# A change to a kernel

A Trainium2 kernel in raw Bass. Each change is traced through the code before it is run; then its result is given, and at the end why.

## The inputs

From the reference program:

~~~python
D_MODEL = 2048
BATCH = 1
SEQ = 256
DEPTH = 1
DEC_BATCH = 8
DEC_SEQ = 1
PAST_LEN = 256
PAGE_SIZE = 128
MIX_WIDTH = D_MODEL
ATT_WIDTH = MIX_WIDTH // 2
CONV_WIDTH = MIX_WIDTH - ATT_WIDTH
V_DIM = 128
N_ATT_HEADS = ATT_WIDTH // V_DIM
QK_HALF = V_DIM // 2
QK_DIM = 2 * QK_HALF
CONV_K = 3
N_GROUPS = 4
EXPERTS_PER_GROUP = 8
N_EXPERTS = N_GROUPS * EXPERTS_PER_GROUP
TOP_K = 2
D_EXPERT = D_MODEL // 4
MOE_BLOCK = 128
Q_BLOCK = 128
EPS = 1e-6
IN_COLS = 3 * ATT_WIDTH + 3 * CONV_WIDTH
kernel_name = "hybrid_diffattn_shortconv_hiermoe_step"
_drawn_inputs = setup_inputs
def setup_inputs(seed: int = 0) -> dict:
    key = jax.random.key(seed)
    ks = jax.random.split(key, 26)
    f32 = jnp.float32
    def nrm(k, shape, scale):
        return jax.random.normal(k, shape, f32) * scale
    n_pages = PAST_LEN // PAGE_SIZE
    n_used = DEC_BATCH * n_pages
    n_pool = n_used + max(1, n_used // 4)
    page_table = jax.random.permutation(ks[5], n_pool)[:n_used].reshape(DEC_BATCH, n_pages).astype(jnp.int32)
    return {
        "x_prompt": nrm(ks[0], (BATCH, SEQ, D_MODEL), 1.0),
        "x_sample": nrm(ks[1], (DEC_BATCH, DEC_SEQ, D_MODEL), 1.0),
        "cache_k": nrm(ks[2], (DEPTH, n_pool, PAGE_SIZE, N_ATT_HEADS, QK_DIM), 1.0),
        "cache_v": nrm(ks[3], (DEPTH, n_pool, PAGE_SIZE, N_ATT_HEADS, V_DIM), 1.0),
        "state_conv": nrm(ks[4], (DEPTH, DEC_BATCH, CONV_K - 1, CONV_WIDTH), 1.0),
        "page_table": page_table,
        "norm_mix": 1.0 + nrm(ks[6], (DEPTH, D_MODEL), 0.02),
        "w_in": nrm(ks[7], (DEPTH, D_MODEL, IN_COLS), D_MODEL ** -0.5),
        "g_q": 1.0 + nrm(ks[8], (DEPTH, QK_HALF), 0.02),
        "g_k": 1.0 + nrm(ks[9], (DEPTH, QK_HALF), 0.02),
        "lam_q1": nrm(ks[10], (DEPTH, QK_HALF), 0.1),
        "lam_k1": nrm(ks[11], (DEPTH, QK_HALF), 0.1),
        "lam_q2": nrm(ks[12], (DEPTH, QK_HALF), 0.1),
        "lam_k2": nrm(ks[13], (DEPTH, QK_HALF), 0.1),
        "g_sub": 1.0 + nrm(ks[14], (DEPTH, V_DIM), 0.02),
        "conv_w": nrm(ks[15], (DEPTH, CONV_K, CONV_WIDTH), CONV_K ** -0.5),
        "w_out": nrm(ks[16], (DEPTH, MIX_WIDTH, D_MODEL), MIX_WIDTH ** -0.5),
        "norm_ffn": 1.0 + nrm(ks[17], (DEPTH, D_MODEL), 0.02),
        "w_router_group": nrm(ks[18], (DEPTH, D_MODEL, N_GROUPS), D_MODEL ** -0.5),
        "b_router_group": nrm(ks[19], (DEPTH, N_GROUPS), 0.01),
        "w_router_expert": nrm(ks[20], (DEPTH, D_MODEL, N_EXPERTS), D_MODEL ** -0.5),
        "b_router_expert": nrm(ks[21], (DEPTH, N_EXPERTS), 0.01),
        "w_gate": nrm(ks[22], (DEPTH, N_EXPERTS, D_MODEL, D_EXPERT), D_MODEL ** -0.5),
        "w_up": nrm(ks[23], (DEPTH, N_EXPERTS, D_MODEL, D_EXPERT), D_MODEL ** -0.5),
        "w_down": nrm(ks[24], (DEPTH, N_EXPERTS, D_EXPERT, D_MODEL), D_EXPERT ** -0.5),
    }
def setup_inputs(seed=0):
    import zlib
    import numpy as np
    out = dict(_drawn_inputs(seed))
    spreads = {}
    factors = {'g_q': 3.228,
     'lam_q1': 5.193,
     'g_sub': 8.403,
     'b_router_group': 4.504,
     'b_router_expert': 26.83,
     'norm_ffn': 4.018}
    for name, (base, spread) in spreads.items():
        noise = np.random.default_rng([zlib.crc32(name.encode()), seed]).standard_normal(out[name].shape)
        drawn = base * np.exp(spread * noise) if base else spread * noise
        out[name] = __import__('jax').numpy.asarray(drawn.astype(out[name].dtype))
    for name, factor in factors.items():
        out[name] = (out[name] * factor).astype(out[name].dtype)
    return out
~~~

## The kernel

This version passes the check below. Parts that the changes do not touch are left out, as marked.

~~~python
from contextlib import ExitStack
import concourse.bass as bass
from concourse import mybir
F32 = mybir.dt.float32
I32 = mybir.dt.int32
ALU = mybir.AluOpType
ACT = mybir.ActivationFunctionType
AX = mybir.AxisListType
P = 128
D = 2048
KT = D // P
SEQ = 256
NB = 8
T = SEQ + NB
TT = 3
H = 8
HD = 128
HALF = HD // 2
ATT = H * HD
CONV = D - ATT
CT = CONV // P
PAST = 256
PAGE = 128
NPG = PAST // PAGE
GROUPS = 4
EPG = 8
NE = GROUPS * EPG
F = D // 4
FC = F // P
EPS = 1e-6
LAM_INIT = 0.8 - 0.6
FAR = -1e30
SLOTS = 8
UNIT = 4096
UC = UNIT // KT
TPU = UC // P
EG = 4
C = P // EG
NG = NE // EG
PASS_SLOTS = NE * C
MAXPASS = -(-T // C)
UPE = 6
UPG = UPE * EG
RG = 8
RE = RG + NE
FRONT = ([("q", u) for u in range(4)] + [("k", u) for u in range(4)] + [("v", u) for u in range(4)]
# ... lines 47 to 51 left out
NFRONT = len(FRONT)
COLUMN = {"q": 0, "k": ATT, "v": 2 * ATT, "B": 3 * ATT, "C": 3 * ATT + CONV, "X": 3 * ATT + 2 * CONV}
TILES = ([("q", h) for h in range(H)] + [("k", h) for h in range(H)] + [("v", h) for h in range(H)]
         + [(c, i) for i in range(CT) for c in "CXB"] + [("W", j) for j in range(KT)])
TILE_AT = {t: n for n, t in enumerate(TILES)}
BCX = 3 * H
PAGES_AT = [3, 3, 3, 3, 2, 2, 0, 0]
PAGES_BY = [sum(PAGES_AT[:i]) for i in range(CT + 1)]
NPAGES = NB * NPG
NIN = BCX + 3 * CT
HEAD0 = 2 * H + 2
SAMPLE0 = HEAD0 + 3 * H
PPU = 4
CONSTS = [("ident", P), ("ones", P), ("fold", C), ("blk", P), ("sel", H * NB), ("dist", SEQ), ("kpos", PAST),
          ("slope", 1), ("neg_c1", 1), ("c0", 1), ("valid", TT), ("kth", MAXPASS), ("eps", 1)]
CONST_AT, _n = {}, 0
for _name, _w in CONSTS:
    CONST_AT[_name] = (_n, _n + _w)
    _n += _w
NCONST = _n
LATE = [("iota", P), ("tri", P), ("base", NE), ("pad", 512 - 2 * P - NE)]
LATE_AT, _n = {}, 0
for _name, _w in LATE:
    LATE_AT[_name] = (_n, _n + _w)
    _n += _w
SLOPES = [2.0 ** (-8.0 * (h + 1) / H) for h in range(H)]
class Steps:
    def __init__(self, eng, sem):
        self.eng, self.sem, self.n, self.base = eng, sem, 0, 0
    def add(self, ins):
        ins.then_inc(self.sem, 1)
        self.n += 1
    def wait(self):
        self.eng.wait_ge(self.sem, self.base + self.n)
    def do(self, ins):
        self.add(ins)
        self.wait()
def build(nc, ins, outs):
    ctx = ExitStack()
    with ctx:
        def sb(name, shape, dt=F32):
            return ctx.enter_context(nc.sbuf_tensor(name, shape, dt))
        def sem(name):
            return ctx.enter_context(nc.semaphore(name))
        ring = sb("ring", [P, SLOTS, UNIT])
        xa = sb("xa", [P, TT, D])
        bc = sb("bc", [P, 2 * KT * T])
        cat = sb("cat", [P, KT, T])
        consts = sb("consts", [P, NCONST])
        small = sb("small", [P, 544])
        gains = sb("gains", [P, KT])
        pages = sb("pages", [1, NPAGES], I32)
        npass_sb = sb("npass_sb", [1, 1], I32)
        xT_dram = nc.dram_tensor("xT_scratch", [P, 2, KT, P], F32).ap()
        qrows_dram = nc.dram_tensor("qrows_scratch", [NB, ATT], F32).ap()
        bank = [ctx.enter_context(nc.psum_tensor(f"bank{i}", [P, 512], F32)) for i in range(8)]
        def const(name):
            a, b = CONST_AT[name]
            return consts[:, a:b]
        late0 = CONST_AT["dist"][0]
        def late(name):
            a, b = LATE_AT[name]
            return consts[:, late0 + a:late0 + b]
        ident = const("ident")
        hT = bc[:, 0:KT * T].rearrange("p (k t) -> p k t", t=T)
        qkT = bc[:, KT * T:].rearrange("p (k t) -> p k t", t=T)
        vrow = xa[:, 0, :].rearrange("p (t c) -> p t c", t=2)
        qrows = xa[0:NB, 0, 0:ATT]
        tmp = xa[:, 1:3, :].rearrange("p a n -> p (a n)")
        prob = tmp[:, 0:768]
        qz = tmp[:, 768:1280].rearrange("p (c q) -> p c q", c=2)
        osq = tmp[:, 1296:1552]
        ord_ = tmp[:, 1560:1816]
        sq = [tmp[:, 1296 + T * i:1296 + T * i + T] for i in range(2)]
        diff = tmp[:, 1824:2208]
# ... lines 127 to 141 left out
        def piece(n):
            o[0] += n
            return small[:, o[0] - n:o[0]]
        rawT = piece(3 * CT + 2 * KT)
        convwT = rawT[:, 0:3 * CT]
        gffnT = rawT[:, 3 * CT:3 * CT + KT]
        prevT = piece(NB * 2 * CT)
# ... lines 149 to 161 left out
        gmix = rawT[:, 3 * CT + KT:]
        gffn = gains[:, :]
        rawrows = ring[:, SLOTS - 1, 0:256]
# ... lines 165 to 167 left out
        spread = ring[:, SLOTS - 2, D:D + TT * P].rearrange("p (t c) -> p t c", t=TT)
        rstdB = ring[:, SLOTS - 3, D:D + T]
# ... lines 170 to 188 left out
        def rt(n):
            o[0] += n
            return catf[:, D + o[0] - n:D + o[0]].rearrange("p (t e) -> p t e", t=TT)
# ... lines 192 to 198 left out
        both = bothf[:, 0:TT * NE].rearrange("p (t e) -> p t e", t=TT)
# ... lines 200 to 208 left out
        pos1, pos2, w1, w2 = (route[:, TT * i:TT * i + TT] for i in range(4))
        slot_full = [sem(f"slot_full{i}") for i in range(SLOTS)]
        x_in = [sem(f"x_in{i}") for i in range(TT)]
        consts_in = sem("consts_in")
        vecs_in = sem("vecs_in")
        late_in = sem("late_in")
        wr_in = sem("wr_in")
        wr_zero = sem("wr_zero")
        pages_in = sem("pages_in")
        x2_zero = sem("x2_zero")
        x_clear = sem("x_clear")
        raw_T = sem("raw_T")
        raw_copied = sem("raw_copied")
        sums1_dve = sem("sums1_dve")
        sums1 = sem("sums1")
        spread_ready = sem("spread_ready")
        factors = sem("factors")
        factors_ready = sem("factors_ready")
        xT_even = sem("xT_even")
        xT_odd = sem("xT_odd")
        xT_stored = sem("xT_stored")
        xT_in = [sem("xT_in0"), sem("xT_in1")]
        xsT_ready = sem("xsT_ready")
        sqrt1 = sem("sqrt1")
        h_T = sem("h_T")
        h_ready = sem("h_ready")
        tile_done = sem("tile_done")
        squared = sem("squared")
        summed = sem("summed")
        rooted = sem("rooted")
        qk_ready = sem("qk_ready")
        v_copied = sem("v_copied")
        rows_T = sem("rows_T")
        rows_out = sem("rows_out")
        v_rows = sem("v_rows")
        q_stored = sem("q_stored")
        stored = [sem("stored0"), sem("stored1")]
        c_copied = sem("c_copied")
# ... lines 247 to 317 left out
        def slot_of(n):
            return n % SLOTS
# ... lines 320 to 324 left out
        def arrived(eng, unit):
            s, value = front_at[unit]
            eng.wait_ge(slot_full[s], value)
        def used_wait(eng, n):
            kind, u = FRONT[n]
            if kind == "KP":
                eng.wait_ge(page_sum, PPU * (u + 1))
            elif kind == "QB":
                eng.wait_ge(page_mul, 8 * (u + 1))
            elif kind == "VP":
                eng.wait_ge(s_pv, u + 1)
            else:
                eng.wait_ge(tile_done, TILE_AT[(kind, TPU * u + TPU - 1)] + 1)
        block = ctx.enter_context(nc.Block())
        @block.sync
        def _(sp):
# ... lines 341 to 343 left out
            for t in range(2):
                sp.dma_start(xa[:, t, :], xp[t]).then_inc(x_in[t], 16)
            sp.dma_start(pages[:, :], ins["page_table"].rearrange("(o b) g -> o (b g)", o=1)).then_inc(pages_in, 16)
            n_vecs = [0]
            def vec(dst, src):
                sp.dma_start(dst, src).then_inc(vecs_in, 16)
                n_vecs[0] += 1
            vec(rawrows[3 * CT + KT:3 * CT + 2 * KT, 0:P], ins["norm_mix"].rearrange("l (k p) -> (l k) p", p=P))
# ... lines 352 to 361 left out
            assert n_vecs[0] == VECS
            sp.wait_ge(vecs_in, VECS * 16)
            sp.wait_ge(consts_in, 16)
            for n, (kind, u) in enumerate(FRONT):
                s = slot_of(n)
                if n == SLOTS - 3:
                    sp.wait_ge(h_ready, KT)
                    sp.wait_ge(act_step, 1)
                if n >= SLOTS:
# ... lines 371 to 395 left out
            def expert_used(m, it):
                j, i = divmod(m, UPE)
                if i % 2 == 0:
                    sp.wait_ge(unit_used, it * (3 * EG) + (3 * j + i // 2 + 1))
                else:
                    sp.wait_ge((g_done, u_done, down_done)[i // 2], it * EG + (j + 1))
            def group(g, it):
                for j in range(EG):
                    for i in range(UPE):
                        m = j * UPE + i
                        s = slot_of(NFRONT + m)
                        src = (wg, wg, wu, wu, wd, wd)[i]
                        expert_used(m - SLOTS, it)
                        sp.dma_start(ring[:, s, :], src[bass.ds(g, 1), :, j, (i % 2) * UNIT:(i % 2 + 1) * UNIT]
                                     .rearrange("o p n -> p (o n)")).then_inc(slot_full[s], 16)
# ... lines 411 to 430 left out
            sp.wait_ge(mix_added[2], last)
            sp.dma_start(outs["y_sample"].rearrange("b o d -> b (o d)"), xa[0:NB, 2, :]).then_inc(y_stored, 16)
            y = outs["y_prompt"].rearrange("o (t p) d -> (o t) p d", p=P)
            sp.wait_ge(mix_added[0], last)
            sp.dma_start(y[0], xa[:, 0, :]).then_inc(y_stored, 16)
            for half in range(2):
                cols = slice(half * (D // 2), (half + 1) * (D // 2))
                sp.wait_ge(mix_added[1], last + 2 * half)
                sp.dma_start(y[1][:, cols], xa[:, 1, cols]).then_inc(y_stored, 16)
            sp.wait_ge(y_stored, 64)
            sp.wait_ge(state_stored, 16)
            sp.wait_ge(stored[0], STORED[0] + 16)
            sp.wait_ge(stored[1], STORED[1] + 16 * NB)
        @block.tensor
        def _(pe):
            pe.wait_ge(consts_in, 16)
            for t in range(TT):
                pe.wait_ge(x_in[t], 16)
            for k in range(KT):
                if k >= 4:
                    pe.wait_ge((xT_even, xT_odd)[k % 2], (k - 4) // 2 + 1)
                for t in range(TT):
                    m = pe.transpose(bank[3 + k % 4][:, P * t:P * t + P], xa[:, t, k * P:(k + 1) * P], ident)
                m.then_inc(h_T, 1)
            pe.wait_ge(vecs_in, VECS * 16)
            nr = 3 * CT + 2 * KT
            pe.transpose(bank[7][:, 0:nr], rawrows[0:nr, 0:P], ident[0:nr, 0:nr])
            pe.transpose(bank[7][:, P:2 * P], rawrows[:, P:2 * P], ident).then_inc(raw_T, 1)
            pe.wait_ge(spread_ready, 1)
            for t in range(TT):
                w = P if t < 2 else NB
                m = pe.matmul(bank[2][:, t * P:t * P + w], const("ones"), spread[:, t, 0:w], start=True, stop=True)
            m.then_inc(factors, 1)
            def bank_free(n):
                if n < 3:
                    if n == 2:
                        pe.wait_ge(factors_ready, 1)
                    return
                kind, i = TILES[n - 3]
                s, value = {"q": (qk_ready, i + 1), "k": (qk_ready, H + i + 1), "v": (v_copied, i + 1),
                            "C": (c_copied, i + 1), "X": (u_ready, i + 1), "B": (conv_ready, i + 1),
                            "W": (y_copied, i + 1)}[kind]
                pe.wait_ge(s, value)
            def tile(n):
                kind, i = TILES[n]
                unit = (kind, i // TPU)
                arrived(pe, unit)
                bank_free(n)
                w = ring[:, front_at[unit][0], :].rearrange("p (k c) -> p k c", k=KT)
                order = range(KT)
                src = hT
                if kind == "W":
                    order = [*range(H, KT), *range(H)]
                    src = cat
                for n_k, k in enumerate(order):
                    if n == 0:
                        pe.wait_ge(h_ready, k + 1)
                    if kind == "W" and n_k == 0 and i == 0:
                        pe.wait_ge(conv_ready, CT)
                    if kind == "W" and n_k == H and i == 0:
                        pe.wait_ge(o_ready, H + 1)
# ... lines 492 to 494 left out
            def half_sums(t):
                pe.wait_ge(squared, t + 1)
                if t >= 1:
                    pe.wait_ge(rooted, t)
                pe.matmul(bank[3][:, 0:T], const("blk"), sq[t % 2], start=True, stop=True).then_inc(summed, 1)
            def rows(t):
                src = qkT[:, t, :] if t < 2 * H else vT[t % 2]
                if t < 2 * H:
                    pe.wait_ge(qk_ready, t + 1)
                else:
                    pe.wait_ge(v_copied, t - 2 * H + 1)
                if t >= 1:
                    pe.wait_ge(rows_out, t)
                if t >= H:
                    for i in range(2):
                        pe.transpose(bank[4][:, i * P:i * P + P], src[:, i * P:i * P + P], ident)
                pe.transpose(bank[4][0:NB, 2 * P:3 * P], src[:, SEQ:T], ident).then_inc(rows_T, 1)
            def head_sums(h):
                pe.wait_ge(o_squared, h + 1)
                if h >= 1:
                    pe.wait_ge(o_rooted, h)
                pe.matmul(bank[3][:, 0:SEQ], const("ones"), osq, start=True, stop=True).then_inc(o_summed, 1)
            def head_scores(h):
                pe.wait_ge(qz_ready, h + 1)
                if h >= 1:
                    pe.wait_ge(biased, h)
                for c in range(2):
                    pe.matmul(bank[5][:, c * SEQ:(c + 1) * SEQ], qz[:, c, P:SEQ], qkT[:, H + h, 0:SEQ],
                              start=True, stop=True)
                for c in range(2):
                    m = pe.matmul(bank[6][:, c * P:(c + 1) * P], qz[:, c, 0:P], qkT[:, H + h, 0:P],
                                  start=True, stop=True)
                m.then_inc(scores, 1)
            def head_turn(h):
                pe.wait_ge(diffed, h + 1)
                if h >= 1:
                    pe.wait_ge(o_ready, h)
                pe.transpose(bank[7][:, 0:P], diff[:, 2 * P:3 * P], ident)
                pe.transpose(bank[7][:, P:2 * P], diff[:, 0:P], ident)
                pe.transpose(bank[7][:, 2 * P:3 * P], diff[:, P:2 * P], ident).then_inc(diff_T, 1)
            def head_pv(h):
                pe.wait_ge(diffT_copied, h + 1)
                pe.wait_ge(v_rows, h + 1)
                pe.matmul(bank[7][:, 0:SEQ], vrow[:, 0, h * HD:(h + 1) * HD], diffT[:, 0:SEQ], start=True, stop=False)
                pe.matmul(bank[7][:, P:SEQ], vrow[:, 1, h * HD:(h + 1) * HD], diffT[:, SEQ:SEQ + P],
                          start=False, stop=True).then_inc(pv, 1)
            def sample_rows():
                pe.wait_ge(page_sum, NPAGES)
                pe.wait_ge(biased, H)
                for g in range(NPG):
                    pe.transpose(bank[5][:, g * PAGE:(g + 1) * PAGE],
                                 keysc[:, g, :, :, :].rearrange("p c h b -> p (c h b)"), ident)
                pe.wait_ge(self_ready, 1)
                pe.matmul(bank[6][:, 0:1], selfqk, const("ones")[:, 0:1], start=True, stop=True).then_inc(s_T, 1)
            def sample_keys():
                pe.wait_ge(s_probs, 1)
                for g in range(NPG):
                    pe.matmul(bank[6][:, g * H * NB:(g + 1) * H * NB], rowsc[:, g * PAGE:(g + 1) * PAGE], const("sel"),
                              start=True, stop=True)
                pe.matmul(bank[6][:, 2 * H * NB:3 * H * NB], const("ones"), selfsel, start=True, stop=True).then_inc(s_pair, 1)
            def sample_pv():
                pe.wait_ge(s_pair_copied, 2)
# ... lines 557 to 569 left out
            def sample_pick():
                pe.wait_ge(s_pv_copied, 2)
                pe.wait_ge(o_rooted, H)
                pick = ident.rearrange("p (j r h) -> p h r j", j=4, h=H)
                for h in range(H):
                    m = pe.matmul(bank[3][:, h * NB:(h + 1) * NB], pvrows[:, h * HD:(h + 1) * HD],
                                  pick[:, h, 0:2, :], start=True, stop=True)
                m.then_inc(s_picked, 1)
            def sample_sums():
                pe.wait_ge(o_squared, H + 1)
                pe.matmul(bank[4][:, 0:H * NB], const("ones"), osq[:, 0:H * NB], start=True, stop=True).then_inc(o_summed, 1)
            for n in range(NIN):
                tile(n)
# ... lines 583 to 601 left out
            pe.wait_ge(stash_ready, 1)
            pe.transpose(bank[5][0:(2 + NB) * CT, 0:P], stash, ident).then_inc(stash_T, 1)
            def y_turn(j):
                pe.wait_ge(y_copied, j + 1)
# ... lines 606 to 639 left out
            with pe.Fori(0, npass) as r:
                with pe.Fori(0, NG) as g:
                    it = r * NG + g
                    def weights(j, i):
                        m = j * UPE + i
                        s = slot_of(NFRONT + m)
                        before = sum(slot_of(NFRONT + x) == s for x in range(m + 1))
                        pe.wait_ge(slot_full[s], it * (16 * UPG // SLOTS) + (front_total[s] + 16 * before))
                        return ring[:, s, :]
                    def unit_products(j, b, i):
                        w = weights(j, 2 * b + i).rearrange("p (k f) -> p k f", f=F)
                        for k in range(8):
                            c = k % 4
                            m = pe.matmul(bank[b][c * C:(c + 1) * C, :], xeT[:, 8 * i + k, j * C:(j + 1) * C], w[:, k, :],
                                          start=i == 0 and k < 4, stop=i == 1 and k >= 4, skip_group_check=True)
                        m.then_inc((unit_used, (g_done, u_done)[b])[i], 1)
# ... lines 656 to 706 left out
                    for c in range(8):
# ... lines 708 to 711 left out
                            pe.wait_ge(mix_added[2], it * 4 + 4)
                        else:
                            pe.wait_ge(mix_added[(c - 2) // 4], it * 4 + ((c - 2) % 4 + (3 if c >= 6 else 1)))
                        pe.matmul(bank[7 - c % 2][:, :], gateT[:, t, :], ye[:, n * 512:(n + 1) * 512],
                                  start=True, stop=True).then_inc(mixed, 1)
        @block.scalar
        def _(act):
            A = nc.scalar.activation
            act.dma_start(consts[:, :], ins["consts"]).then_inc(consts_in, 16)
            act.wait_ge(x_in[0], 16)
            A(sqjunk, xa[:, 0, :], ACT.Square, accum_out=ssum[:, 0:1]).then_inc(sums1, 1)
            act.wait_ge(x_in[2], 16)
            act.wait_ge(sums1, 1)
            A(sqjunk, xa[:, 2, :], ACT.Square, accum_out=ssum[:, 2:3]).then_inc(sums1, 1)
            act.wait_ge(consts_in, 16)
            act.wait_ge(sums1, 2)
            act.wait_ge(sums1_dve, 1)
            A(srstd[:, 0:TT], ssum[:, 0:TT], ACT.Sqrt, bias=const("eps"), scale=1.0 / D).then_inc(sqrt1, 1)
            for k in range(0, KT, 2):
                act.wait_ge(h_T, k + 1)
                A(cat[:, k, :], bank[3 + k % 4][:, 0:T], ACT.Copy).then_inc(xT_even, 1)
            act.wait_ge(raw_T, 1)
            A(rawT, bank[7][:, 0:3 * CT + 2 * KT], ACT.Copy)
            A(prevT, bank[7][:, P:2 * P], ACT.Copy).then_inc(raw_copied, 1)
            act.wait_ge(xT_odd, KT // 2)
            act.wait_ge(xT_even, KT // 2)
            for t in range(2):
                act.dma_start(xT_dram[:, t], cat[:, :, t * P:(t + 1) * P]).then_inc(xT_stored, 16)
            act.wait_ge(act_step, 1)
            A(lamv[:, 0:2], lamv[:, 0:2], ACT.Exp).then_inc(act_step, 1)
            n_stored = [0, 0]
            def square(t):
                act.wait_ge(tile_done, t + 1)
                if t >= 2:
                    act.wait_ge(summed, t - 1)
                A(sq[t % 2], bank[t % 3][:, 0:T], ACT.Square).then_inc(squared, 1)
            def root(t):
                act.wait_ge(summed, t + 1)
                if t >= 2:
                    act.wait_ge(qk_ready, t - 1)
                A(rstd[t % 2], bank[3][:, 0:T], ACT.Sqrt, bias=const("eps")).then_inc(rooted, 1)
            def copy_v(h):
                t = 2 * H + h
                act.wait_ge(tile_done, t + 1)
                if h >= 2:
                    act.wait_ge(rows_T, t - 1)
                A(vT[t % 2], bank[t % 3][:, 0:T], ACT.Copy)
                A(vTs[:, h * NB:(h + 1) * NB], bank[t % 3][:, SEQ:T], ACT.Copy).then_inc(v_copied, 1)
            def rows_outgoing(t):
                stage, s = kvstage[t % 2], stored[t % 2]
                cols = slice((t % H) * HD, (t % H + 1) * HD)
                act.wait_ge(rows_T, t + 1)
                if t < H:
                    A(qrows[:, cols], bank[4][0:NB, 2 * P:3 * P], ACT.Copy).then_inc(rows_out, 1)
                    if t == H - 1:
                        act.wait_ge(rows_out, H)
# ... lines 768 to 776 left out
                if t >= 2 * H:
                    A(vrow[:, :, cols], bank[4][:, 0:2 * P].rearrange("p (t c) -> p t c", t=2), ACT.Copy).then_inc(v_rows, 1)
                else:
                    A(stage[:, 0:2 * P], bank[4][:, 0:2 * P], ACT.Copy)
                A(stage[0:NB, 2 * P:3 * P], bank[4][0:NB, 2 * P:3 * P], ACT.Copy).then_inc(rows_out, 1)
                act.wait_ge(rows_out, t + 1)
                name = "k" if t < 2 * H else "v"
# ... lines 784 to 791 left out
            def head_root(h, cols=SEQ):
                act.wait_ge(o_summed, h + 1)
                if h >= 1:
                    act.wait_ge(o_ready, h)
                A(ord_[:, 0:cols], bank[3 if h < H else 4][:, 0:cols], ACT.Sqrt, bias=const("eps"), scale=1.0 / HD).then_inc(o_rooted, 1)
            for n in range(NIN):
                if n < 2 * H:
# ... lines 799 to 801 left out
                elif (n - BCX) % 3 == 0:
                    i = (n - BCX) // 3
                    act.wait_ge(tile_done, n + 1)
                    if i >= 1:
                        act.wait_ge(u_ready, i)
                    A(ctmp, bank[n % 3][:, 0:T], ACT.Copy).then_inc(c_copied, 1)
                if 1 <= n <= 2 * H:
                    root(n - 1)
# ... lines 810 to 819 left out
                if stage == 1 and 0 <= h < H:
                    act.wait_ge(diff_T, h + 1)
                    A(diffT, bank[7][:, 0:3 * P], ACT.Copy).then_inc(diffT_copied, 1)
                if stage == 2 and 0 <= h < H:
                    act.wait_ge(pv, h + 1)
# ... lines 825 to 838 left out
            act.wait_ge(stash_T, 1)
            A(outrows[0:(2 + NB) * CT, :], bank[5][0:(2 + NB) * CT, 0:P], ACT.Copy).then_inc(stash_out, 1)
            act.wait_ge(stash_out, 1)
            act.dma_start(outs["conv_prompt"].rearrange("l o r (i p) -> (l o r i) p", p=P), outrows[0:2 * CT, :]
                          ).then_inc(stored[0], 16)
            for b in range(NB):
                act.dma_start(outs["conv_sample"].rearrange("l b r (i p) -> (l b) r i p", p=P)[b, 1],
                              outrows[(2 + b) * CT:(3 + b) * CT, :]).then_inc(stored[1], 16)
            def row_squares(j):
                act.wait_ge(y_added, j + 1)
                if j >= 1:
                    act.wait_ge(sums2, j)
                for t in range(TT):
                    ins_ = A(junk_act[t], xa[:, t, j * P:(j + 1) * P], ACT.Square, accum_out=ssq[:, t, j:j + 1])
                ins_.then_inc(sums2, 1)
# ... lines 854 to 856 left out
            act.wait_ge(y_T, KT)
            A(logitsT, bank[6][0:RE, 0:T], ACT.Copy).then_inc(logits_copied, 1)
            row_squares(KT - 1)
            act.wait_ge(ssq_sum, 1)
            act.wait_ge(stored[0], STORED[0] + 16)
            act.wait_ge(stored[1], STORED[1] + 16 * NB)
            A(srstd[:, 0:TT], ssum[:, 0:TT], ACT.Sqrt, bias=const("eps"), scale=1.0 / D).then_inc(sqrt2, 1)
            act.wait_ge(gex_ready, 1)
            A(gex, gex, ACT.Exp).then_inc(gexed, 1)
# ... lines 866 to 868 left out
            with act.Fori(0, npass) as r:
                with act.Fori(0, NG) as g:
                    it = r * NG + g
                    act.wait_ge(gate_T, it + 1)
                    A(gateT, bank[3][:, 0:TT * P].rearrange("p (t s) -> p t s", t=TT), ACT.Copy).then_inc(gateT_copied, 1)
                    for j in range(EG):
                        act.wait_ge(g_done, it * EG + (j + 1))
                        A(g_sb, bank[0][:, :], ACT.Copy).then_inc(g_copied, 1)
                        act.wait_ge(folded, it * EG + (j + 1))
                        A(actT, bank[3][:, 0:P].rearrange("p (c s) -> p c s", c=FC), ACT.Silu).then_inc(silu_done, 1)
                        act.wait_ge(down_done, it * EG + (j + 1))
                        for n in range(2):
                            A(ye[j * C:(j + 1) * C, n * 512:(n + 1) * 512], bank[2][n * C:(n + 1) * C, :], ACT.Copy
                              ).then_inc(ye_act, 1)
        @block.vector
        def _(dve):
            V = nc.vector
            st = Steps(dve, dve_step)
            dve.wait_ge(x_in[1], 16)
            V.tensor_tensor_reduce(sqjunk2, xa[:, 1, :], xa[:, 1, :], 1.0, 0.0, ALU.mult, ALU.add, ssum[:, 1:2]
                                   ).then_inc(sums1_dve, 1)
            for k in range(1, KT, 2):
                dve.wait_ge(h_T, k + 1)
                V.tensor_copy(cat[:, k, :], bank[3 + k % 4][:, 0:T]).then_inc(xT_odd, 1)
            dve.wait_ge(sqrt1, 1)
            st.do(V.reciprocal(srstd[:, 0:TT], srstd[:, 0:TT]))
            for t in range(TT):
                ins_ = V.tensor_scalar(spread[:, t, :], ident, srstd[:, t:t + 1], None, ALU.mult)
            ins_.then_inc(spread_ready, 1)
            dve.wait_ge(factors, 1)
            V.tensor_copy(rstdB, bank[2][:, 0:T]).then_inc(factors_ready, 1)
            dve.wait_ge(factors_ready, 1)
            dve.wait_ge(raw_copied, 1)
            dve.wait_ge(xT_even, KT // 2)
            dve.wait_ge(xT_odd, KT // 2)
            for k in range(KT):
                V.scalar_tensor_tensor(hT[:, k, :], cat[:, k, :], gmix[:, k:k + 1], rstdB, ALU.mult, ALU.mult).then_inc(h_ready, 1)
            V.tensor_copy(xsT, cat[:, :, SEQ:T]).then_inc(xsT_ready, 1)
            for i in range(2):
                st.do(V.tensor_tensor_reduce(lamprod, lamraw[:, 2 * i * HALF:(2 * i + 1) * HALF],
                                             lamraw[:, (2 * i + 1) * HALF:(2 * i + 2) * HALF], 1.0, 0.0,
                                             ALU.mult, ALU.add, lamv[:, i:i + 1]))
            V.tensor_scalar(gqk[:, 0:1], gqk[:, 0:1], HALF ** -0.5, None, ALU.mult).then_inc(act_step, 1)
            st.add(V.tensor_scalar(gsub[:, 1:2], gsub[:, 0:1], 1.0 - LAM_INIT, None, ALU.mult))
            dve.wait_ge(act_step, 2)
            st.do(V.tensor_tensor(lamv[:, 2:3], lamv[:, 0:1], lamv[:, 1:2], ALU.subtract))
            st.do(V.tensor_scalar(lamv[:, 2:3], lamv[:, 2:3], LAM_INIT, None, ALU.add))
            st.do(V.tensor_scalar(lamv[:, 3:4], lamv[:, 2:3], -1.0, None, ALU.mult))
            st.do(V.tensor_tensor(lamv[:, 0:1], lamv[:, 2:3], const("neg_c1"), ALU.mult))
            st.do(V.tensor_tensor(lamv[:, 0:1], lamv[:, 0:1], const("c0"), ALU.add))
            def normalise(t):
                r = rstd[t % 2]
                dve.wait_ge(rooted, t + 1)
                st.do(V.reciprocal(r, r))
                V.scalar_tensor_tensor(qkT[:, t, :], bank[t % 3][:, 0:T], gqk[:, t // H:t // H + 1], r,
                                       ALU.mult, ALU.mult).then_inc(qk_ready, 1)
            prev = prevT.rearrange("p (b j i) -> p b j i", b=NB, j=2)
            out = stash.rearrange("p (r i) -> p r i", i=CT)
            def page(j):
                b, g = divmod(j, NPG)
                dve.wait_ge(page_mul, j + 1)
                s, _ = front_at[("KP", j // PPU)]
                src = ring[:, s, (j % PPU) * ATT:(j % PPU + 1) * ATT].rearrange("p (h c d) -> p h c d", h=H, c=2)
                V.tensor_reduce(keysc[:, g, :, :, b].rearrange("p c h -> p h c"), src, AX.X, ALU.add).then_inc(page_sum, 1)
            def head_out(h):
                dve.wait_ge(o_rooted, h + 1)
                st.do(V.reciprocal(ord_, ord_))
                V.scalar_tensor_tensor(cat[:, h, 0:SEQ], bank[7][:, 0:SEQ], gsub[:, 1:2], ord_, ALU.mult, ALU.mult
                                       ).then_inc(o_ready, 1)
            def bias_scores(i):
                dve.wait_ge(scores, i + 1)
                for c in range(2):
                    st.add(V.scalar_tensor_tensor(prob[:, c * SEQ:(c + 1) * SEQ], const("dist"), SLOPES[i],
                                                  bank[5][:, c * SEQ:(c + 1) * SEQ], ALU.mult, ALU.add))
                for c in range(2):
                    st.add(V.scalar_tensor_tensor(prob[:, 512 + c * P:512 + (c + 1) * P], const("dist")[:, P:2 * P], SLOPES[i],
                                                  bank[6][:, c * P:(c + 1) * P], ALU.mult, ALU.add))
                st.wait()
                st.do(V.tensor_reduce(nmax[:, 0:2], prob[:, 0:512].rearrange("p (c k) -> p c k", c=2), AX.X, ALU.max, negate=True))
                V.tensor_reduce(nmax[:, 2:4], prob[:, 512:768].rearrange("p (c k) -> p c k", c=2), AX.X, ALU.max, negate=True
                                ).then_inc(biased, 1)
            def difference(i):
                dve.wait_ge(exped, 4 * (i + 1))
                if i >= 1:
                    dve.wait_ge(diff_T, i)
                st.do(V.reciprocal(rsum, esum))
                st.do(V.tensor_scalar(rsum[:, 1:2], rsum[:, 1:2], lamv[:, 3:4], None, ALU.mult))
                st.do(V.tensor_scalar(rsum[:, 3:4], rsum[:, 3:4], lamv[:, 3:4], None, ALU.mult))
                st.add(V.tensor_scalar(diff[:, 0:256], prob[:, 0:256], rsum[:, 0:1], None, ALU.mult))
                st.do(V.tensor_scalar(diff[:, 256:384], prob[:, 512:640], rsum[:, 2:3], None, ALU.mult))
                st.add(V.scalar_tensor_tensor(diff[:, 0:256], prob[:, 256:512], rsum[:, 1:2], diff[:, 0:256], ALU.mult, ALU.add))
                V.scalar_tensor_tensor(diff[:, 256:384], prob[:, 640:768], rsum[:, 3:4], diff[:, 256:384], ALU.mult, ALU.add
                                       ).then_inc(diffed, 1)
# ... lines 962 to 974 left out
            def conv_output(i):
                n = BCX + 3 * i + 2
                dve.wait_ge(tile_done, n + 1)
                if i == 3:
                    for x in range(2):
                        dve.wait_ge(stored[x], STORED[x])
                V.tensor_tensor(cat[:, CT + i, :], conv, bank[n % 3][:, 0:T], ALU.mult).then_inc(conv_ready, 1)
            def self_scores():
                st.do(V.memset(selfqk, 0.0))
                for c in range(2):
                    q = slice(c * HALF, (c + 1) * HALF)
                    ins_ = V.tensor_tensor(selfqk[q, c * H * NB:(c + 1) * H * NB].rearrange("p (h b) -> p h b", h=H),
                                           qkT[q, 0:H, SEQ:T], qkT[q, H:2 * H, SEQ:T], ALU.mult)
                    if c == 0:
                        st.do(ins_)
                    else:
                        ins_.then_inc(self_ready, 1)
            def sample_max():
                dve.wait_ge(s_T, 1)
                st.add(V.scalar_tensor_tensor(rowsc[:, 0:PAST], const("kpos"), const("slope"), bank[5][:, 0:PAST], ALU.mult, ALU.add))
                st.do(V.tensor_copy(rowsc[:, PAST:PAST + 1], bank[6][:, 0:1]))
                V.tensor_reduce(nmax[:, 0:1], rowsc, AX.X, ALU.max, negate=True).then_inc(s_biased, 1)
                dve.wait_ge(s_exped, 1)
                st.do(V.reciprocal(rsum[:, 0:1], esum[:, 0:1]))
                st.do(V.tensor_tensor(rsum[:, 0:1], rsum[:, 0:1], lamv[:, 0:1], ALU.mult))
                st.do(V.tensor_scalar(rowsc, rowsc, rsum[:, 0:1], None, ALU.mult))
                V.tensor_scalar(selfsel, const("sel"), rowsc[:, PAST:PAST + 1], None, ALU.mult).then_inc(s_probs, 1)
                st.do(V.memset(pairw, 0.0))
            def sample_weights():
                dve.wait_ge(s_pair, 1)
                st.add(V.tensor_tensor(selfsel, bank[6][:, 2 * H * NB:3 * H * NB], vTs, ALU.mult))
                w = bank[6][:, 0:2 * H * NB].rearrange("p (g h b) -> p g h b", g=NPG, h=H)
                for r in range(2):
                    V.tensor_copy(pairw[:, :, 4 * r:4 * r + 4, r * H:(r + 1) * H].rearrange("p g b h -> p g h b"),
                                  w[:, :, :, 4 * r:4 * r + 4]).then_inc(s_pair_copied, 1)
            def sample_copy():
                for x in range(2):
                    dve.wait_ge(stored[x], STORED[x])
                dve.wait_ge(s_pv, NB // 2)
                for half in range(2):
                    V.tensor_copy(pvrows[:, half * 512:(half + 1) * 512], bank[4 + half][:, :]).then_inc(s_pv_copied, 1)
            def sample_whole():
                dve.wait_ge(s_picked, 1)
                st.wait()
                V.tensor_tensor(osamp[:, 0:H * NB], selfsel, bank[3][:, 0:H * NB], ALU.add).then_inc(s_whole, 1)
            for n in range(NIN):
                if 1 <= n <= 2 * H:
                    normalise(n - 1)
                if n == 2 * H + 1:
                    st.add(V.memset(upad[:, 0:2], 0.0))
                    dve.wait_ge(raw_copied, 1)
                    dve.wait_ge(qk_ready, 2 * H)
                    self_scores()
# ... lines 1028 to 1048 left out
                if n == SAMPLE0 + 3:
                    sample_whole()
            dve.wait_ge(conv_ready, CT)
            st.wait()
            V.tensor_copy(lamv[:, 1:2], lamv[:, 0:1]).then_inc(stash_ready, 1)
# ... lines 1054 to 1058 left out
            for j in range(KT + 1):
# ... lines 1060 to 1069 left out
                if j >= 1:
# ... lines 1071 to 1073 left out
                    V.tensor_copy(xa[:, 0:2, cols], b[:, 0:2 * P].rearrange("p (t c) -> p t c", t=2))
                    V.tensor_copy(xa[0:NB, 2, cols], b[0:NB, 2 * P:3 * P]).then_inc(y_added, 1)
            dve.wait_ge(sums2, KT)
            V.tensor_reduce(ssum[:, 0:TT].unsqueeze(2), ssq, AX.X, ALU.add).then_inc(ssq_sum, 1)
            dve.wait_ge(sqrt2, 1)
            st.do(V.reciprocal(srstd[:, 0:TT], srstd[:, 0:TT]))
            def rows_of(x, n):
                return x.unsqueeze(1).to_broadcast([P, TT, n])
# ... lines 1082 to 1091 left out
            def top(x, best, idx, at):
                for t in range(TT):
                    st.add(V.max(best[:, t, :], x[:, t, :]))
                st.wait()
                for t in range(TT):
                    st.add(V.max_index(idx[:, t, :], best[:, t, :], x[:, t, :]))
                st.wait()
                st.do(V.tensor_copy(at, idx))
# ... lines 1100 to 1115 left out
            st.do(V.tensor_tensor(both, oh1, oh2, ALU.add))
            V.tensor_tensor(both, both, const("valid").unsqueeze(2).to_broadcast([P, TT, NE]), ALU.mult).then_inc(assigned, 1)
            dve.wait_ge(gexed, 2)
            st.add(V.tensor_reduce(gs, gex, AX.X, ALU.add))
# ... lines 1120 to 1198 left out
        def _(pool):
            G = nc.gpsimd
            G.memset(xa[:, 2, :], 0.0).then_inc(x_clear, 1)
            pool.wait_ge(x_clear, 1)
            xs = ins["x_sample"].rearrange("b o d -> b (o d)")
            pool.dma_start(xa[0:NB, 2, :], xs).then_inc(x_in[2], 16)
            pool.dma_start(outs["conv_sample"][0, :, 0, :], ins["state_conv"][0, :, 1, :]).then_inc(state_stored, 16)
            pool.wait_ge(h_T, KT)
            G.memset(qz, 0.0).then_inc(qz_zero, 1)
            pool.wait_ge(qz_zero, 1)
            def split_q(h):
                pool.wait_ge(qk_ready, h + 1)
                if h >= 1:
                    pool.wait_ge(scores, h)
                G.tensor_copy(qz[0:HALF, 0, :], qkT[0:HALF, h, 0:SEQ]).then_inc(qz_zero, 1)
                pool.wait_ge(qz_zero, h + 2)
                G.tensor_copy(qz[HALF:P, 1, :], qkT[HALF:P, h, 0:SEQ]).then_inc(qz_ready, 1)
                pool.wait_ge(qz_ready, h + 1)
            def multiply_page(j):
                b = j // NPG
                if j % PPU == 0:
                    arrived(pool, ("KP", j // PPU))
                if b % 4 == 0 and j % NPG == 0:
                    arrived(pool, ("QB", b // 4))
                s, _ = front_at[("KP", j // PPU)]
                sq_, _ = front_at[("QB", b // 4)]
                kp = ring[:, s, (j % PPU) * ATT:(j % PPU + 1) * ATT]
                G.tensor_tensor(kp, kp, ring[:, sq_, (b % 4) * ATT:(b % 4 + 1) * ATT], ALU.mult).then_inc(page_mul, 1)
# ... lines 1227 to 1260 left out
VECS = 14
STORED = (32 * H, 32 * H)
LOOP_STEPS = 3 * TT + 2 * (TT - 1) + 1
def _constants():
    import numpy as np
    c = np.zeros((P, NCONST), np.float32)
    def put(name, x):
        a, b = CONST_AT[name]
        c[:, a:b] = x
# ... lines 1270 to 1272 left out
    put("fold", np.tile(np.eye(C), (EG, 1)))
    put("blk", np.kron(np.eye(2), np.ones((HALF, HALF))) / HALF)
    put("sel", np.tile(np.eye(H * NB), (2, 1)))
# ... lines 1276 to 1278 left out
    put("slope", np.tile(np.repeat(SLOPES, NB), 2)[:, None])
# ... lines 1280 to 1285 left out
    def put_late(name, x):
        a, b = LATE_AT[name]
        late[:, a:b] = x
# ... lines 1289 to 1292 left out
_OUTS = [("y_prompt", (1, SEQ, D)), ("y_sample", (NB, 1, D)), ("k_prompt", (1, 1, SEQ, H, HD)),
         ("v_prompt", (1, 1, SEQ, H, HD)), ("conv_prompt", (1, 1, 2, CONV)), ("k_sample", (1, NB, 1, H, HD)),
         ("v_sample", (1, NB, 1, H, HD)), ("conv_sample", (1, NB, 2, CONV))]
def kernel(**inputs):
    import numpy as np
    import concourse.bacc as bacc
    from concourse.bass_utils import run_bass_kernel_spmd
    nc = bacc.Bacc("TRN2", target_bir_lowering=False, num_devices=1)
    arrays = {name: np.ascontiguousarray(a) for name, a in {**inputs, **_constants()}.items()}
    ins = {name: nc.dram_tensor(f"in_{name}", a.shape, mybir.dt.from_np(a.dtype), kind="ExternalInput").ap()
           for name, a in arrays.items()}
    outs = {name: nc.dram_tensor(f"out_{name}", shape, F32, kind="ExternalOutput").ap() for name, shape in _OUTS}
    build(nc, ins, outs)
    r = run_bass_kernel_spmd(nc, [{f"in_{name}": a for name, a in arrays.items()}], core_ids=[0])
    return tuple(r.results[0][f"out_{name}"] for name, _ in _OUTS)
~~~

## The check

Each version is built for the chip and then run in the instruction-level simulator with its race detector on. The run must end, and the outputs must be finite and agree with the reference within bounds. A version can fail by a data race, a semaphore race, a deadlock, NaN or inf, wrong values, a read of memory that it has not written, or a refusal by the build. The simulator fills memory that was never written with NaN and refuses most reads of bytes that still belong to an earlier tile. The race detector takes semaphore waits and drains, with what follows from them, as order. Queue order serves between TensorE's matmuls and transposes, except in the row-tile case below; on another engine it does not order a compute instruction's write after an earlier compute instruction's read, whatever the distance. It also counts as data races, when nothing orders them, two engines on one PSUM bank and 32-partition quadrant, reads included; two matmuls from different row tiles of one tiling mode into one bank and quadrant; and two Pool instructions in which different Q7 cores both read or both write the same 16 partitions, the cores being counted from each operand's start partition. A wait on an engine's compute instruction covers its earlier compute instructions. Most reads of SBUF or PSUM bytes last written under another tensor's name are refused, padding included.

## Change 1, to the kernel above

~~~diff
--- before.py
+++ after.py
@@ -75,6 +75,7 @@
     LATE_AT[_name] = (_n, _n + _w)
     _n += _w
 SLOPES = [2.0 ** (-8.0 * (h + 1) / H) for h in range(H)]
+XBANKS = (3, 4, 5, 6, 1)
 class Steps:
     def __init__(self, eng, sem):
         self.eng, self.sem, self.n, self.base = eng, sem, 0, 0
@@ -105,6 +106,8 @@
         xT_dram = nc.dram_tensor("xT_scratch", [P, 2, KT, P], F32).ap()
         qrows_dram = nc.dram_tensor("qrows_scratch", [NB, ATT], F32).ap()
         bank = [ctx.enter_context(nc.psum_tensor(f"bank{i}", [P, 512], F32)) for i in range(8)]
+        def x_bank(k):
+            return bank[XBANKS[k % len(XBANKS)]]
         def const(name):
             a, b = CONST_AT[name]
             return consts[:, a:b]
@@ -224,8 +227,7 @@
         spread_ready = sem("spread_ready")
         factors = sem("factors")
         factors_ready = sem("factors_ready")
-        xT_even = sem("xT_even")
-        xT_odd = sem("xT_odd")
+        xT_copied = sem("xT_copied")
         xT_stored = sem("xT_stored")
         xT_in = [sem("xT_in0"), sem("xT_in1")]
         xsT_ready = sem("xsT_ready")
@@ -447,22 +449,25 @@
             for t in range(TT):
                 pe.wait_ge(x_in[t], 16)
             for k in range(KT):
-                if k >= 4:
-                    pe.wait_ge((xT_even, xT_odd)[k % 2], (k - 4) // 2 + 1)
+                if k >= len(XBANKS):
+                    pe.wait_ge(xT_copied, k - len(XBANKS) + 1)
                 for t in range(TT):
-                    m = pe.transpose(bank[3 + k % 4][:, P * t:P * t + P], xa[:, t, k * P:(k + 1) * P], ident)
+                    m = pe.transpose(x_bank(k)[:, P * t:P * t + P], xa[:, t, k * P:(k + 1) * P], ident)
                 m.then_inc(h_T, 1)
-            pe.wait_ge(vecs_in, VECS * 16)
-            nr = 3 * CT + 2 * KT
-            pe.transpose(bank[7][:, 0:nr], rawrows[0:nr, 0:P], ident[0:nr, 0:nr])
-            pe.transpose(bank[7][:, P:2 * P], rawrows[:, P:2 * P], ident).then_inc(raw_T, 1)
-            pe.wait_ge(spread_ready, 1)
-            for t in range(TT):
-                w = P if t < 2 else NB
-                m = pe.matmul(bank[2][:, t * P:t * P + w], const("ones"), spread[:, t, 0:w], start=True, stop=True)
-            m.then_inc(factors, 1)
+                if k == len(XBANKS) - 1:
+                    pe.wait_ge(vecs_in, VECS * 16)
+                    nr = 3 * CT + 2 * KT
+                    pe.transpose(bank[7][:, 0:nr], rawrows[0:nr, 0:P], ident[0:nr, 0:nr])
+                    pe.transpose(bank[7][:, P:2 * P], rawrows[:, P:2 * P], ident).then_inc(raw_T, 1)
+                    pe.wait_ge(spread_ready, 1)
+                    for t in range(TT):
+                        w = P if t < 2 else NB
+                        m = pe.matmul(bank[2][:, t * P:t * P + w], const("ones"), spread[:, t, 0:w], start=True, stop=True)
+                    m.then_inc(factors, 1)
             def bank_free(n):
                 if n < 3:
+                    if n == 1:
+                        pe.wait_ge(xT_copied, KT)
                     if n == 2:
                         pe.wait_ge(factors_ready, 1)
                     return
@@ -727,14 +732,14 @@
             act.wait_ge(sums1, 2)
             act.wait_ge(sums1_dve, 1)
             A(srstd[:, 0:TT], ssum[:, 0:TT], ACT.Sqrt, bias=const("eps"), scale=1.0 / D).then_inc(sqrt1, 1)
-            for k in range(0, KT, 2):
+            for k in range(KT):
                 act.wait_ge(h_T, k + 1)
-                A(cat[:, k, :], bank[3 + k % 4][:, 0:T], ACT.Copy).then_inc(xT_even, 1)
-            act.wait_ge(raw_T, 1)
-            A(rawT, bank[7][:, 0:3 * CT + 2 * KT], ACT.Copy)
-            A(prevT, bank[7][:, P:2 * P], ACT.Copy).then_inc(raw_copied, 1)
-            act.wait_ge(xT_odd, KT // 2)
-            act.wait_ge(xT_even, KT // 2)
+                A(cat[:, k, :], x_bank(k)[:, 0:T], ACT.Copy).then_inc(xT_copied, 1)
+                if k == len(XBANKS) - 1:
+                    act.wait_ge(raw_T, 1)
+                    A(rawT, bank[7][:, 0:3 * CT + 2 * KT], ACT.Copy)
+                    A(prevT, bank[7][:, P:2 * P], ACT.Copy).then_inc(raw_copied, 1)
+            act.wait_ge(xT_copied, KT)
             for t in range(2):
                 act.dma_start(xT_dram[:, t], cat[:, :, t * P:(t + 1) * P]).then_inc(xT_stored, 16)
             act.wait_ge(act_step, 1)
@@ -887,9 +892,6 @@
             dve.wait_ge(x_in[1], 16)
             V.tensor_tensor_reduce(sqjunk2, xa[:, 1, :], xa[:, 1, :], 1.0, 0.0, ALU.mult, ALU.add, ssum[:, 1:2]
                                    ).then_inc(sums1_dve, 1)
-            for k in range(1, KT, 2):
-                dve.wait_ge(h_T, k + 1)
-                V.tensor_copy(cat[:, k, :], bank[3 + k % 4][:, 0:T]).then_inc(xT_odd, 1)
             dve.wait_ge(sqrt1, 1)
             st.do(V.reciprocal(srstd[:, 0:TT], srstd[:, 0:TT]))
             for t in range(TT):
@@ -899,9 +901,8 @@
             V.tensor_copy(rstdB, bank[2][:, 0:T]).then_inc(factors_ready, 1)
             dve.wait_ge(factors_ready, 1)
             dve.wait_ge(raw_copied, 1)
-            dve.wait_ge(xT_even, KT // 2)
-            dve.wait_ge(xT_odd, KT // 2)
             for k in range(KT):
+                dve.wait_ge(xT_copied, k + 1)
                 V.scalar_tensor_tensor(hT[:, k, :], cat[:, k, :], gmix[:, k:k + 1], rstdB, ALU.mult, ALU.mult).then_inc(h_ready, 1)
             V.tensor_copy(xsT, cat[:, :, SEQ:T]).then_inc(xsT_ready, 1)
             for i in range(2):
~~~

### Trace

1. The diff, in order.
   - New tuple `XBANKS = (3, 4, 5, 6, 1)` and helper `x_bank(k)`: PSUM banks for the x transposes, five instead of four.
   - Semaphores `xT_even` and `xT_odd` become one, `xT_copied`.
   - PE: the loop waits `xT_copied >= k - 4` from k = 5. The raw-row transposes (bank 7) and the factor matmuls (bank 2) move inside, after k = 4. `bank_free(1)` waits `xT_copied >= 16`.
   - ACT: copies all 16 k into `cat`. The `rawT`/`prevT` copies move after k = 4. One wait `xT_copied >= KT` precedes the `xT_dram` stores.
   - DVE: the odd-k copies go.
   - DVE: the two waits before the `hT` loop become `xT_copied >= k + 1` inside it.

2. Bank reuse. k = 0..4 uses banks 3, 4, 5, 6, 1 with no wait. k = 5 uses bank 3 and waits `xT_copied >= 1`, the copy of k = 0, also bank 3. k = 9 uses bank 1 and waits 5, the copy of k = 4. k = 15 uses bank 3 and waits 11, the copy of k = 10. `xT_copied` has ACT as its only incrementer and rises in copy order, so each value names one copy. On the read side, `h_T >= k + 1` comes from the last of the three transposes, and PE matmuls complete in order, so all three 128-column parts are in the bank.

3. Can ACT read a bank while PE writes it? At most five k values are outstanding, and they have distinct banks. The other PE writes in the window go to banks 7 and 2, neither in `XBANKS`. No shared bank or quadrant remains.

4. Does the early block close a cycle? After k = 4 PE waits `vecs_in >= 224`. The printed SP code issues vecs with no wait; lines 352-361 are left out, and no dependence can be claimed from them. PE issues raw_T, then waits `spread_ready`. DVE gives that after `sqrt1`. ACT gives `sqrt1` after `sums1 >= 2` and `sums1_dve >= 1`, before any x copy; neither needs PE. Then PE issues factors and goes to k = 5, whose wait is met by ACT's copy 0, needing only `h_T >= 1`. ACT's copy 4 needs `h_T >= 5`, issued before the block. ACT then waits `raw_T`, which PE raises without waiting on ACT's copies. DVE waits factors, `raw_copied`, then copies 1..16. Every edge points backwards, so no deadlock here.

5. Bank 2: PE writes columns 0:128, 128:256 and 256:264. DVE reads 0:T = 264 after `factors`, all written. Tile 2 is the next writer and still waits `factors_ready`. Bank 7: ACT reads 0:nr and 128:256 after `raw_T`. Its next printed writer, `head_turn(0)`, waits `diffed`, raised by DVE long after it waited `raw_copied`.

6. Bank 1 is new to the front: tile 1 writes bank n % 3 = 1. `bank_free(1)` waits all 16 copies, which covers the ACT read of k = 14. Tile 0 writes bank 0, untouched by x. Bank 3's next user, `half_sums(0)`, waits `squared >= 1`, an ACT instruction after every copy, so the copy of k = 15 is covered. Bank 4 in `rows(0)` waits `qk_ready`, whose chain passes DVE's wait for copy 16. Banks 5 and 6 follow `qz_ready`, later still.

7. Removed DVE waits and blocks. The even and odd waits covered cat reads. Now trip k waits `xT_copied >= k + 1` before reading `cat[:, k, :]`: k = 0 waits 1, k = 7 waits 8, k = 15 waits 16. `xsT` reads all k after the wait for 16, so it is covered. `gmix` lies in `rawT`, covered by `raw_copied`; `rstdB` by `factors_ready`.

8. ACT now writes odd planes of `cat`. Could they hit an earlier access by another engine? Before this point the printed earlier writes are `sqjunk` and `sqjunk2`, whose placement is left out. ACT's waits on `sums1 >= 2` and `sums1_dve >= 1` order both before the first copy, whichever bytes they occupy. For `hT`, DVE's `sqrt1` wait covers ACT's squares, and its own reduction is covered because `sqrt1` follows ACT's wait on `sums1_dve`.

9. Transitive order formerly carried by `xT_odd`: Pool waits `h_T >= 16`, then clears `qz` in xa[:, 1, :]. DVE's reduction reads that row. PE at k = 15 passed `xT_copied >= 11`, and ACT had waited `sums1_dve` before copying; PE also passed `spread_ready`. The read is ordered before the memset, as are all PE transposes of xa.

10. Does slot reloading race with the moved reads? `rawrows` is in ring slot 7, `spread` in slot 6, `rstdB` in slot 5. SP loads slot 5 onward only after `h_ready >= 16`. DVE raised that after waiting `raw_copied` (hence `raw_T`) and `factors`, and the last `hT` instruction covers the `rstdB` reads. All three are closed.

11. Stores: `act.dma_start(xT_dram[:, t], cat...)` waits 16 copies, including the odd ones. The later writers of `cat` against those DMA reads depend on `xT_stored` waits in lines left out and not altered by the diff. A surviving name `xT_even` or `xT_odd` in an unprinted line would stop the build, but every printed use is replaced.

12. Operands: ACT reads fp32 PSUM and writes fp32 SBUF, 264 columns in one bank, legal. Transposes write 384 of 512 columns. The copies read 0:264, whose third part is written. xa[:, 2, :] was cleared and loaded before `x_in[2]`, so no NaN arises. `x_bank` is defined before the engine blocks.

13. Weighing. No race, cycle, unwritten read or illegal operand follows from the printed lines. The riskiest new access is bank 1, shared by transpose k = 14 and tile 1, closed by `pe.wait_ge(xT_copied, KT)`. Next is the mid-loop `spread_ready` wait, closed by ACT's `sqrt1` preceding its copies. The forecast is a pass, with small doubt left to unseen lines.

Verdict before the run: it passes the check (chance of passing: 93 in 100).

### Result

The version passed the check.

## Why change 1 passed

A near version failed with a data race:

~~~text
PsumBankConflict: PSUM bank conflict (core 0): Activation READ(bank3) and the earlier DVE READ(bank3) both use PSUM bank 3, partitions 0-31, and nothing orders them: the earlier instruction is DVE instruction #13 and engine Activation is only synchronized with DVE instructions through #8.
[cut]
~~~

From that version to this one:

~~~diff
--- before.py
+++ after.py
@@ -452,5 +452,4 @@
                 if k >= len(XBANKS):
                     pe.wait_ge(xT_copied, k - len(XBANKS) + 1)
-                    pe.wait_ge(h_ready, k - len(XBANKS) + 1)
                 for t in range(TT):
                     m = pe.transpose(x_bank(k)[:, P * t:P * t + P], xa[:, t, k * P:(k + 1) * P], ident)
@@ -904,7 +903,6 @@
             dve.wait_ge(raw_copied, 1)
             for k in range(KT):
-                dve.wait_ge(h_T, k + 1)
-                V.scalar_tensor_tensor(hT[:, k, :], x_bank(k)[:, 0:T], gmix[:, k:k + 1], rstdB, ALU.mult, ALU.mult).then_inc(h_ready, 1)
-            dve.wait_ge(xT_copied, KT)
+                dve.wait_ge(xT_copied, k + 1)
+                V.scalar_tensor_tensor(hT[:, k, :], cat[:, k, :], gmix[:, k:k + 1], rstdB, ALU.mult, ALU.mult).then_inc(h_ready, 1)
             V.tensor_copy(xsT, cat[:, :, SEQ:T]).then_inc(xsT_ready, 1)
             for i in range(2):
~~~

The easiest place to break was who reads the x banks. Here only ACT reads them, through `A(cat[:, k, :], x_bank(k)[:, 0:T], ACT.Copy)`. DVE takes its operand from SBUF: `V.scalar_tensor_tensor(hT[:, k, :], cat[:, k, :], ...)`, after `dve.wait_ge(xT_copied, k + 1)`. For k = 0 that is 1, for k = 15 it is 16. ACT is the sole incrementer, so each value covers its own copy.

In the near version each DVE trip waited only `h_T >= k + 1` and read `x_bank(k)[:, 0:T]` itself. For k = 0 to 4 the earlier `raw_copied` wait still put ACT's copies first. From k = 5 ACT's copy of the same k also waited only for `h_T`, so nothing ordered the two reads. The message reports exactly such a pair, `Activation READ(bank3)` and `DVE READ(bank3)`. It does not give k; two reads of the same k are likely, and in bank 3 that leaves k = 5, 10 or 15. The gap from #8 to #13 fits: PE's wait `h_ready >= k - 4` orders ACT's copy of k only after DVE's read of k - 5, five instructions earlier.

The rule is in the check: two engines on one PSUM bank and quadrant are a race when nothing orders them, reads included. The Trainium skill's PSUM page agrees for the chip, where overlapping ScalarE and VectorE reads raised `PSUM_COLLISION`; neither version was run there.

PE's reuse is closed by `xT_copied >= k - 4` from k = 5, and bank 1 passes to tile 1 through `pe.wait_ge(xT_copied, KT)`.

The trace in hindsight. The forecast was right. Steps 2 and 7 decided it: banks are rewritten only after ACT's copy, and DVE reads `cat` after that copy. The trace never stated outright that DVE no longer reads the x banks, nor asked about ACT against DVE on one bank, though step 1 records that the DVE copies go; step 13 ranked bank 1 first instead. Steps 4, 8 and 11 named left-out lines: the vecs loads, the placement of `sqjunk` and `sqjunk2`, the later `xT_stored` waits. Step 6 took tile 1's bank from the readers' `n % 3`, as the matmul line of `tile` is not printed. The pass settles the doubts about a surviving `xT_even` or `xT_odd`, and about a cycle around `spread_ready`, for the build and simulator only.

To carry over. When PSUM evacuation moves to one engine, list every reader of each bank, and check that a second engine either reads the SBUF copy behind that copy's semaphore or is ordered against the first reader, since two reads of one bank and quadrant already conflict.
